# A change to a kernel

A Trainium2 kernel in raw Bass. Each change is traced through the code before it is run; then its result is given, and at the end why.

## The inputs

From the reference program:

~~~python
D_MODEL = 1024
BATCH = 1
SEQ = 512
DEPTH = 1
NORM_EPS = 1e-6
NEG_INF = -1e30
TOP_BONUS = 1e9
NUM_BUCKETS = 32
T5_MAX_DISTANCE = 128
NSA_HEADS = 8
NSA_KV_GROUPS = 2
NSA_HEAD_DIM = 64
CMP_LEN = 32
CMP_STRIDE = 16
SEL_BLOCK = 64
SEL_TOPK = 16
WINDOW = 512
NSA_Q_BLOCK = 128
NSA_WIDTH = NSA_HEADS * NSA_HEAD_DIM
NSA_KV_WIDTH = NSA_KV_GROUPS * NSA_HEAD_DIM
N_NSA_BRANCH = 3
GLA_HEADS = 4
GLA_KEY_DIM = 64
GLA_VAL_DIM = 128
GLA_GATE_RANK = 16
GLA_GATE_TAU = 16.0
GLA_CHUNK = 64
MOBA_HEADS = 8
MOBA_HEAD_DIM = 64
MOBA_BLOCK = 256
MOBA_TOPK = 3
MOBA_Q_BLOCK = 32
MOBA_WIDTH = MOBA_HEADS * MOBA_HEAD_DIM
N_BRANCHES = 3
FFN_HIDDEN = ((8 * D_MODEL + 3 * 256 - 1) // (3 * 256)) * 256
D_IN = sum(SPLIT_SIZES)
kernel_name = 'hybrid_nsa_gla_moba_block'
_drawn_inputs = setup_inputs
def setup_inputs(seed: int = 0) -> dict:
    key = jax.random.key(seed)
    ks = jax.random.split(key, 22)
    L, dk = DEPTH, NSA_HEAD_DIM
    def nrm(k, shape, scale):
        return jax.random.normal(k, shape, jnp.float32) * scale
    return {
        'x': nrm(ks[0], (BATCH, SEQ, D_MODEL), 1.0),
        'rel_bias': nrm(ks[1], (NUM_BUCKETS, NSA_HEADS + MOBA_HEADS), 0.2),
        'norm_mix_pre': 1.0 + nrm(ks[2], (L, D_MODEL), 0.02),
        'norm_mix_post': 1.0 + nrm(ks[3], (L, D_MODEL), 0.02),
        'norm_ffn_pre': 1.0 + nrm(ks[4], (L, D_MODEL), 0.02),
        'norm_ffn_post': 1.0 + nrm(ks[5], (L, D_MODEL), 0.02),
        'w_in': nrm(ks[6], (L, D_MODEL, D_IN), D_MODEL ** -0.5),
        'nsa_pe_k': nrm(ks[7], (L, CMP_LEN, dk), 0.1),
        'nsa_pe_v': nrm(ks[8], (L, CMP_LEN, dk), 0.1),
        'nsa_cmp_k_w1': nrm(ks[9], (L, CMP_LEN * dk, dk), (CMP_LEN * dk) ** -0.5),
        'nsa_cmp_k_w2': nrm(ks[10], (L, dk, dk), dk ** -0.5),
        'nsa_cmp_v_w1': nrm(ks[11], (L, CMP_LEN * dk, dk), (CMP_LEN * dk) ** -0.5),
        'nsa_cmp_v_w2': nrm(ks[12], (L, dk, dk), dk ** -0.5),
        'gla_gate_w2': nrm(ks[13], (L, GLA_GATE_RANK, GLA_HEADS * GLA_KEY_DIM), GLA_GATE_RANK ** -0.5),
        'gla_gate_b': nrm(ks[14], (L, GLA_HEADS * GLA_KEY_DIM), 0.1),
        'gla_norm': 1.0 + nrm(ks[15], (L, GLA_VAL_DIM), 0.02),
        'w_branch_a': nrm(ks[16], (L, NSA_WIDTH, D_MODEL), NSA_WIDTH ** -0.5),
        'w_branch_b': nrm(ks[17], (L, GLA_HEADS * GLA_VAL_DIM, D_MODEL), (GLA_HEADS * GLA_VAL_DIM) ** -0.5),
        'w_branch_c': nrm(ks[18], (L, MOBA_WIDTH, D_MODEL), MOBA_WIDTH ** -0.5),
        'w_out': nrm(ks[19], (L, D_MODEL, D_MODEL), D_MODEL ** -0.5),
        'w_ffn_in': nrm(ks[20], (L, D_MODEL, 2 * FFN_HIDDEN), D_MODEL ** -0.5),
        'w_ffn_out': nrm(ks[21], (L, FFN_HIDDEN, D_MODEL), FFN_HIDDEN ** -0.5),
    }
def setup_inputs(seed=0):
    import zlib
    import numpy as np
    out = dict(_drawn_inputs(seed))
    spreads = {}
    factors = {'norm_mix_post': 3.635,
     'norm_ffn_pre': 3.462,
     'norm_ffn_post': 16.234,
     'nsa_pe_k': 34.768,
     'gla_norm': 3.809,
     'rel_bias': 2.716,
     'nsa_pe_v': 4.48}
    for name, (base, spread) in spreads.items():
        noise = np.random.default_rng([zlib.crc32(name.encode()), seed]).standard_normal(out[name].shape)
        drawn = base * np.exp(spread * noise) if base else spread * noise
        out[name] = jnp.asarray(drawn.astype(out[name].dtype))
    for name, factor in factors.items():
        out[name] = (out[name] * factor).astype(out[name].dtype)
    return out
~~~

## The kernel

This version passes the check below. Parts that the changes do not touch are left out, as marked.

~~~python
from contextlib import ExitStack
import numpy as np
import concourse.bass as bass
from concourse import mybir
F32 = mybir.dt.float32
F32R = mybir.dt.float32r
BF16 = mybir.dt.bfloat16
U16 = mybir.dt.uint16
U8 = mybir.dt.uint8
ALU = mybir.AluOpType
ACT = mybir.ActivationFunctionType
AX = mybir.AxisListType
P = 128
SEQ, D = 512, 1024
NT = SEQ // P
KD = D // P
# ... lines 17 to 22 left out
A_Q, A_KC, A_VC, A_KS, A_VS, A_KW, A_VW, A_G = 0, 512, 640, 768, 896, 1024, 1152, 1280
B_Q, B_K, B_V, B_R, B_LR = 1304, 1560, 1816, 2328, 2840
C_Q, C_K, C_V, M_G = 2856, 3368, 3880, 4392
STRAIGHT = ([("nx", j) for j in range(3)] + [("bq", 0), ("bq", 1), ("bk", 0), ("bk", 1)]
            + [("bv", j) for j in range(4)] + [("br", j) for j in range(4)]
            + [("kc", 0), ("vc", 0), ("w1k", 0), ("w1v", 0), ("ks", 0), ("kw", 0), ("aq", 0), ("aq", 1)]
            + [("aq", 2), ("aq", 3)]
            + [("cq", j) for j in range(4)] + [("cv", j) for j in range(4)] + [("ck", j) for j in range(4)])
C_MERGE = len(STRAIGHT)
N_GATES = 3 * KD
C_GATE = C_MERGE
C_BR = C_GATE + N_GATES
C_OUT = C_BR + N_GATES // 2
C_FIN = C_OUT + 8
C_FOUT = C_FIN + 2 * NF
N_CHUNKS = C_FOUT + NF
F_PLAIN = 4
C_SEVEN = C_FIN + 2 * F_PLAIN
N_SEVEN = C_FOUT - C_SEVEN
N_PAIRS = N_SEVEN // 2
OPERANDS = ("a11", "s1", "a12", "s2", "s4", "s3", "a22")
N_OPERANDS = len(OPERANDS) * N_PAIRS
RING = 10
XT_PART = (0, 1, 2, 2, 3, 3, 4, 4)
PRODUCTS = ([(0, 0), (0, 1), (1, 0), (1, 1), (2, 0), (2, 1), (0, 2), (1, 2), (2, 2)]
            + [(n, b) for n in range(3, KD) for b in range(3)])
PRODUCT_BANKS = (0, 1, 6, 7, 2, 3)
ADDS_BEFORE = [sum(b > 0 for _, b in PRODUCTS[:s]) for s in range(N_GATES)]
OUT_ORDER = [(0, 0), (0, 1), (1, 0), (1, 1), (3, 0), (2, 1), (2, 0), (3, 1)]
NX_K, NX_W = ((0, 1), (2, 3, 4), (5, 6, 7)), 2 * P + 40
# ... lines 53 to 59 stand in the diff
S_REL, S_BACK = S_CK2, S_CV2
D_BACK, D_CMP, D_NEAR, N_CMP = 527, 1008, 384, 56
NEAR_AT = 10
WARM = 15
def bucket_of(distance):
    n = np.maximum(distance, 1).astype(np.float32)
    large = 16 + (np.log(n / np.float32(16)) / np.float32(np.log(8.0)) * 16).astype(np.int32)
    return np.where(distance < 16, distance, np.minimum(large, 31))
BUCKET_FROM = [int(np.nonzero(bucket_of(np.arange(256)) == b)[0][0]) for b in range(16, 32)]
GELU_1 = 2 * (2 / np.pi) ** 0.5
GELU_3 = GELU_1 * 0.044715
SBUF_BASE = 16512
KX_PARTS = [(odd, g) for odd in range(2) for g in range(2)]
LEVELS = [64, 32, 16, 8, 4, 2, 1]
def single_bank_chunks():
    index = {}
    for c, (kind, j) in enumerate(STRAIGHT):
        if kind not in ("bv", "br", "nx", "cv"):
            index[c] = len(index)
    return index
SINGLE = single_bank_chunks()
TM_USE = {"nx": 0, "bv": 1, "br": 2, "ot": 3, "cv": 5}
AUX = (["rr", "lrT", "z0", "z1", "bT0", "bT1"] + [f"lv{l}_{t}" for l in range(7) for t in range(2)]
       + ["lv7", "cmp", "cbias"])
C_O = STRAIGHT.index(("kc", 0))
AUX_AT = {name: i for i, name in enumerate(AUX)}
TILE_ORDER = (3, 2, 1, 0)
N_HEADS = 16
PASSES = [(br, n) for n in range(8) for br in ("s", "w")] + [("m", n) for n in range(8, N_HEADS)]
UNITS = [(br, n, i) for br, n in PASSES for i in TILE_ORDER]
N_NSA = 64
T_LAG, PV_LAG = 6, 8
STEPS = len(UNITS) + PV_LAG + 6
# ... lines 93 to 96 left out
LAST_OF = {head_units(n)[1]: n for n in range(N_HEADS)}
UNITS_PER_GATE = len(UNITS) // N_GATES
assert UNITS_PER_GATE * N_GATES == len(UNITS) and UNITS_PER_GATE == 4
# ... lines 100 to 110 left out
def program(nc, wpack, small_d, rows_d, mask_d, x_d, xt_d, pre_d, out_d):
    ctx = ExitStack()
    with ctx:
# ... lines 114 to 150 left out
        gate_dram = nc.dram_tensor("gate_logits", (N_GATES, P, SEQ), F32, kind="Internal").ap()
# ... lines 152 to 238 left out
        w_lo_pool, w_lo_dve = sem("w_lo_pool"), sem("w_lo_dve")
# ... lines 240 to 268 left out
        ob_out, ob_back = sem("ob_out"), sem("ob_back")
        v_hi = sem("v_hi")
        ak_swap = sem("ak_swap")
        ck_swap = [sem("ck_swap0"), sem("ck_swap1")]
        band_in = [sem("band_in0"), sem("band_in1")]
        bias_far, s_full, s_max, s_exp = sem("bias_far"), sem("s_full"), sem("s_max"), sem("s_exp")
        s_rcp, s_prob, t_full, pv_done = sem("s_rcp"), sem("s_prob"), sem("t_full"), sem("pv_done")
        t_hi, t_lo = sem("t_hi"), sem("t_lo")
        head_part, head_sum = sem("head_part"), sem("head_sum")
        head_hi, head_lo = sem("head_hi"), sem("head_lo")
        gl_copied, p_full = sem("gl_copied"), sem("p_full")
        gl_stored = [sem("gl_stored0"), sem("gl_stored1")]
        gl_read = [sem(f"gl_read{i}") for i in range(4)]
        d_sig, d_free, d_acc, d_mh, d_ml = sem("d_sig"), sem("d_free"), sem("d_acc"), sem("d_mh"), sem("d_ml")
        y_weighted, z_weighted = sem("y_weighted"), sem("z_weighted")
        y_full, y_sq, y_ms, y_rstd, x1_ready = sem("y_full"), sem("y_sq"), sem("y_ms"), sem("y_rstd"), sem("x1_ready")
        x_sq, x_ms, x_rstd, n_ready, n_T = sem("x_sq"), sem("x_ms"), sem("x_rstd"), sem("n_ready"), sem("n_T")
        n_hi, n_lo = sem("n_hi"), sem("n_lo")
        f_sig, f_free, a_hi, a_lo = sem("f_sig"), sem("f_free"), sem("a_hi"), sem("a_lo")
        z_full, z_sq, z_ms, z_rstd, out_ready = (sem("z_full"), sem("z_sq"), sem("z_ms"), sem("z_rstd"),
                                                 sem("out_ready"))
        tx_sum, tx_hi, tx_lo = sem("tx_sum"), sem("tx_hi"), sem("tx_lo")
        op_sum, op_hi, op_lo, op_used = sem("op_sum"), sem("op_hi"), sem("op_lo"), sem("op_used")
        part_out = sem("part_out")
        x_out = [sem("x_out_act"), sem("x_out_dve")]
        y_out, z_out_, c22_out = sem("y_out"), sem("z_out"), sem("c22_out")
        g_sig = sem("g_sig")
        block = ctx.enter_context(nc.Block())
        def landed(eng, slot, turn):
            eng.wait_ge(w_in[slot], 16 * (turn + 1))
# ... lines 299 to 305 stand in the diff
        def raw_free(eng, c):
            if C_SEVEN <= c < C_FOUT:
                eng.wait_ge(op_lo, len(OPERANDS) * ((c - C_SEVEN) // 2 + 1))
            else:
                eng.wait_ge(w_hi, count(c) + 1)
                lo_split(eng, c)
        def operand_slot(eng, o):
            if o >= RING:
                eng.wait_ge(op_used, used_at(o - RING))
            else:
                eng.wait_ge(w_used, C_FIN + 4 if o < 6 else C_SEVEN)
        def operand_raw(p, name):
            c = C_SEVEN + 2 * p + (name[1] == "2")
            cols = slice(512 * (name[2] == "2"), 512 * (name[2] == "2") + 512)
            return raw[:, c % RAW_SLOTS, cols], c
        def operand_in(eng, c):
            landed(eng, c % RAW_SLOTS, c // RAW_SLOTS)
        def seven_bank(p, i):
            return bank[3 * (p % 2) + i][:, 0:256]
        def width_of(c):
            return NX_W * len(NX_K[c]) if c < len(NX_K) else CHUNK
        def split_weights(c):
            return extra.get(c) or (wh[:, c % SPLIT_SLOTS, :], wl[:, c % SPLIT_SLOTS, :])
        def slot_free(eng, c):
            if c < N_FIRST:
                return
            if c in (C_OUT + 4, C_OUT + 5, C_FIN, C_FIN + 1):
                eng.wait_ge(pv_done, len(UNITS))
            elif c in (C_FIN + 2, C_FIN + 3):
                eng.wait_ge(d_ml, KD)
            elif c in (C_OUT + 6, C_OUT + 7):
                eng.wait_ge(w_used, c - 3)
            elif c in (C_FIN + 4, C_FIN + 5):
                eng.wait_ge(w_used, C_OUT + 8)
            elif c in (N_CHUNKS - 2, N_CHUNKS - 1):
                eng.wait_ge(op_used, N_OPERANDS)
                eng.wait_ge(f_free, NF + 2)
            elif c in (C_FOUT, C_FOUT + 1):
# ... lines 344 to 391 left out
        def probs(u):
            i = UNITS[u][2]
            return sc[:, u // 4 % 3, P_AT[i]:P_AT[i] + P * (i + 1)]
        def stat_of(u, k):
            i = UNITS[u][2]
            return ast[:, u // 4 % 3, k, i:i + 1]
        def far_bias(eng, n):
            h = head_column(n)
            eng.tensor_copy(fullb[:, n % 2, 0:256], small[:, S_FAR + h:S_FAR + h + 1].broadcast_to([P, 256])).then_inc(bias_far, 1)
# ... lines 401 to 427 left out
        def attention_act(sa, hi):
            sa.wait_ge(near_out, 32)
            for u in range(STEPS):
                if u < len(UNITS):
                    sa.wait_ge(s_max, u + 1)
                    sa.activation(probs(u), probs(u), ACT.Exp, bias=stat_of(u, 0), scale=-1.0,
                                  accum_out=stat_of(u, 1)).then_inc(s_exp, 1)
                v = u - T_LAG
                if 0 <= v < len(UNITS):
# ... lines 437 to 441 left out
                n = LAST_OF.get(u - PV_LAG - 1)
# ... lines 443 to 448 left out
                n = LAST_OF.get(u - PV_LAG - 2)
# ... lines 450 to 455 left out
                if u % 4 == 1 and 0 <= u // 4 - 1 < N_GATES + 2:
                    f = u // 4 - 1
                    if f < N_GATES:
                        sa.wait_ge(w_used, C_GATE + f + 1)
# ... lines 460 to 462 left out
                    hi(C_GATE + f + 2)
# ... lines 464 to 470 left out
        def compressed_scores(ve, link):
# ... lines 472 to 483 left out
            ve.tensor_tensor(pcs[:, :, :], pcs[:, :, :], cst[:, 0, :].unsqueeze(2).broadcast_to([P, 32, 32]),
                             ALU.subtract).then_inc(cs_sub, 1)
        def compressed_probs(ve, link):
# ... lines 487 to 491 left out
            link(ve.tensor_tensor(cst[:, 3, :].rearrange("p (t h) -> p t h", t=NT),
                                  cst[:, 2, :].rearrange("p (t h) -> p t h", t=NT),
                                  gate[:, :, :].rearrange("p t (h b) -> p t h b", b=3)[:, :, :, 0], ALU.mult))
            ve.wait_ge(ob_out, 32)
            for g in range(2):
                for copy in range(2):
                    at_ = 64 * g + 32 * copy
                    ve.tensor_tensor(pcs2[:, :, :, at_:at_ + 32],
                                     pcs[:, :, :].rearrange("p (t g q) n -> p q t g n", t=NT, g=2)[:, :, :, g, :],
                                     cst[:, 3, :].rearrange("p (t g q) -> p q t g", t=NT, g=2)[:, :, :, g:g + 1]
                                     .broadcast_to([P, 4, NT, 32]), ALU.mult).then_inc(cs_prob, 1)
        def compressed_low(ve, pair):
            ve.wait_ge(cs_T, pair + 1)
            for g in range(2):
                rows = slice(64 * g + 32, 64 * g + 64)
                ve.tensor_tensor(pcT[pair][rows, :], bank[6 + pair % 2][rows, :], pcT[pair][rows, :].bitcast(F32),
                                 ALU.subtract).then_inc(cs_lo, 1)
        def attention_dve(ve, link, lo, stacked_low):
            ve.wait_ge(ob_out, 32)
            ve.wait_ge(near_out, 32)
            for u in range(STEPS):
                if u < len(UNITS):
                    k = UNITS[u][1]
                    n = P * (UNITS[u][2] + 1)
                    ve.wait_ge(s_full, u + 1)
                    if u % 4 == 0 and u >= 12:
                        ve.wait_ge(t_full, u - 8)
                    if u in FIRST_OF:
                        ve.wait_ge(bias_far, k + 1)
                        ve.wait_ge(band_in[k % 2], 16 * (k // 2 + 1))
                    ve.tensor_tensor_reduce(probs(u), score_bank(u)[:, 0:n], fullb[:, k % 2, 512 - n:512],
# ... lines 523 to 530 stand in the diff
                H = u // 4 - 1
                if u % 4 == 0 and 0 <= H < len(PASSES):
                    br, n = PASSES[H]
                    mine = ast[:, H % 3, :, :]
                    ve.wait_ge(s_exp, 4 * H + 4)
                    if H >= 3:
                        ve.wait_ge(s_prob, 4 * (H - 2))
                    if br == "m":
                        ve.reciprocal(mine[:, 2, :], mine[:, 1, :]).then_inc(s_rcp, 1)
                    else:
# ... lines 541 to 546 stand in the diff
                    ve.wait_ge(t_hi, v + 1)
                    ve.tensor_tensor(ptl[v % 3][:, 0:n], bank[2 + v % 2][:, 0:n], pth[v % 3][:, 0:n].bitcast(F32),
                                     ALU.subtract).then_inc(t_lo, 1)
                n = LAST_OF.get(u - PV_LAG - 2)
                if n is not None:
# ... lines 552 to 558 stand in the diff
            aux_out(te, "cbias")
            single_out(te, slot_of("aq", 3))
            single_out(te, slot_of("aq", 2))
            for t in range(NT):
                te.wait_ge(tm_free[t], 4)
                for h in range(8):
                    g, p = h // 4, h % 4
                    last = mm(bank[t][:, 64 * h:64 * h + 64], aqs[:, 2 * p + g, P * t:P * t + P],
                              ckc[:, :, 32 * g:32 * g + 32], start=True, stop=True)
                last.then_inc(cs_full, 1)
        def compressed_transposes(te, pairs):
            te.wait_ge(cs_prob, 4)
            for pair in pairs:
                if pair >= 2:
                    te.wait_ge(cs_lo, 2 * (pair - 1))
                for t in range(NT):
                    last = te.transpose(bank[6 + pair % 2][:, t * P:t * P + P], pcs2[:, pair, t, :], ident[:, :])
                last.then_inc(cs_tr, 1)
        def branch_part(te, three, s, ks):
            b = PRODUCTS[s][1]
            c, part, out = C_BR + s // 2, s % 2, bank[PRODUCT_BANKS[s % 6]]
            xh, xl = [(oa[:, :, 0, :], oa[:, :, 1, :]), (ob2[:, 0, :, :], ob2[:, 1, :, :]),
                      (oc[:, :, 0, :], oc[:, :, 1, :])][b]
            if ks[0] == 0:
                if part == 0:
                    te.wait_ge(w_hi, c + 1)
                    lo_split(te, c)
                if s == 0:
                    te.wait_ge(head_lo, 8)
                if s == 1:
                    te.wait_ge(ob_back, 32)
                if s < 2:
                    te.wait_ge(s_max, len(UNITS) - 1 + s)
                elif s < 4:
                    te.wait_ge(gl_copied, N_GATES - 3 + s)
                elif s < 6:
                    te.wait_ge(t_lo, len(UNITS))
# ... lines 596 to 605 left out
        def attention_pe(te, mm, three):
# ... lines 607 to 610 left out
            for u in range(STEPS):
                if u < len(UNITS):
                    br, n, i = UNITS[u]
# ... lines 614 to 622 left out
                if 0 <= v < len(UNITS):
                    j, H = 3 - v % 4, v // 4
                    te.wait_ge(s_prob, v + 1)
# ... lines 626 to 632 left out
                if 0 <= v < len(UNITS):
# ... lines 634 to 651 left out
                if u < len(UNITS):
                    f, r = divmod(u, UNITS_PER_GATE)
                    c = C_GATE + f
# ... lines 655 to 664 left out
                elif u < len(UNITS) + PV_LAG:
                    s, half = divmod(u - len(UNITS), 2)
                    branch_part(te, three, s, (2 * half, 2 * half + 1))
        @block.sync
        def _(sp):
# ... lines 670 to 705 left out
            for c in range(N_FIRST, C_GATE + RAW_SLOTS):
# ... lines 707 to 732 left out
            for u in range(STEPS):
                n = LAST_OF.get(u - 1)
# ... lines 735 to 742 left out
                if u % 4 == 3 and u // 4 < N_GATES:
                    fetch(C_GATE + u // 4 + RAW_SLOTS)
                f = u // 4 - 1
                if u % 4 == 2 and 0 <= f < N_GATES:
# ... lines 747 to 757 left out
            first = C_BR + RAW_SLOTS
            for stored_half in gl_stored:
                sp.wait_ge(stored_half, 16 * N_GATES // 2)
            sp.wait_ge(s_full, len(UNITS))
            sp.wait_ge(s_max, len(UNITS))
            sp.wait_ge(pv_done, len(UNITS))
            for j in range(N_GATES // 2):
                if first + j < C_OUT:
                    fetch(first + j)
                elif first + j < C_OUT + RAW_SLOTS:
                    fetch(first + j)
                for f in (2 * j + 4, 2 * j + 5):
                    if f < N_GATES:
# ... lines 771 to 774 left out
                elif 4 + NT <= j < 6 + NT:
# ... lines 776 to 782 left out
                cols = slice(0, D) if t < NT - 1 else slice(0, 512)
                sp.wait_ge(out_ready, t + 1)
                sp.dma_start(out_d[0, t * P:(t + 1) * P, cols], x1[:, t, cols]).then_inc(stored, 16)
            sp.wait_ge(stored, 16 * (NT + 1))
        @block.gpsimd
        def _(pool):
            pool.memset(ident[:, :], 0.0).then_inc(zeros_ready, 1)
            pool.memset(tri[:, :], 1.0 / 16).then_inc(zeros_ready, 1)
            pool.memset(minus_half[:, :], -0.5).then_inc(zeros_ready, 1)
            pool.memset(flip[:, :], 0.0).then_inc(zeros_ready, 1)
            pool.wait_ge(zeros_ready, 4)
            pool.affine_select(out=ident[:, :], in_=ident[:, :], compare_op=ALU.not_equal, fill=1.0, base=0,
                               pattern=[[-1, P]], channel_multiplier=1).then_inc(const_ready, 1)
            pool.affine_select(out=tri[:, :], in_=tri[:, :], compare_op=ALU.is_ge, fill=0.0, base=0,
                               pattern=[[1, P]], channel_multiplier=-1).then_inc(const_ready, 1)
            pool.memset(attnT[:, :, :, :], 0.0).then_inc(const_ready, 1)
            pool.wait_ge(const_ready, 3)
            pool.affine_select(out=flip[:, :], in_=flip[:, :], compare_op=ALU.not_equal, fill=1.0, base=1 - 2 * N_CMP,
                               pattern=[[1, 2 * N_CMP]], channel_multiplier=1).then_inc(flip_ready, 1)
            pool.wait_ge(flip_ready, 1)
            pool.wait_ge(xw_lo, KD)
            pool.memset(qblock[:, :, :, :, :], 0.0).then_inc(const_ready, 1)
            for t in range(NT):
                pool.wait_ge(ms_ready, t + 1)
                pool.tensor_tensor(stat[:, 4 + t:5 + t], stat[:, t:t + 1], minus_half[:, 0:1], ALU.pow).then_inc(rstd_ready, 1)
            def lo(c):
                s, b = c % RAW_SLOTS, c % SPLIT_SLOTS
                n = width_of(c)
                landed(pool, s, c // RAW_SLOTS)
# ... lines 812 to 827 stand in the diff
                    pool.memset(state[:, :, :, :], 0.0).then_inc(const_ready, 1)
                k = c - C_O
                if 0 <= k < NT:
# ... lines 831 to 842 stand in the diff
                pool.wait_ge(y_ms, t + 1)
                pool.tensor_tensor(stat[:, 8 + t:9 + t], stat[:, 4 + t:5 + t], minus_half[:, 0:1],
                                   ALU.pow).then_inc(y_rstd, 1)
            def x_power(t):
                pool.wait_ge(x_ms, t + 1)
                pool.tensor_tensor(stat[:, 24 + t:25 + t], stat[:, 20 + t:21 + t], minus_half[:, 0:1],
                                   ALU.pow).then_inc(x_rstd, 1)
            for t in range(NT):
                y_power(t)
                x_power(t)
            for t in range(NT):
                pool.wait_ge(z_ms, t + 1)
                pool.tensor_tensor(stat[:, 40 + t:41 + t], stat[:, 36 + t:37 + t], minus_half[:, 0:1],
                                   ALU.pow).then_inc(z_rstd, 1)
        @block.scalar
        def _(sa):
            sa.dma_start(pre[:, :], pre_d[:, :]).then_inc(pre_in, 16)
            sa.wait_ge(zeros_ready, 3)
            sa.activation(stat[:, 90:91], minus_half[:, 0:1], ACT.Copy)
            def hi(c):
                s = c % RAW_SLOTS
                n = width_of(c)
                landed(sa, s, c // RAW_SLOTS)
                if c >= SPLIT_SLOTS:
                    slot_free(sa, c)
                sa.activation(split_weights(c)[0][:, 0:n], raw[:, s, 0:n], ACT.Copy).then_inc(w_hi, 1)
            def input_hi(k):
                sa.wait_ge(xT_in[XT_PART[k]], 16 * XT_PART.count(XT_PART[k]))
                sa.activation(xwh[:, k, :], xT[:, k, :], ACT.Copy, scale=pre[:, k:k + 1]).then_inc(xw_hi, 1)
# ... lines 872 to 898 left out
            for c in range(len(NX_K) - 1, C_MERGE):
                kind, j = STRAIGHT[c]
                if kind == "nx":
                    sa.wait_ge(rstd_ready, NT)
                    for t in range(NT):
                        tile_done(sa, c, 0, t)
                        sa.activation(agx[:, t, :], bank[t][:, 2 * P:NX_W], ACT.Copy, scale=rstd(t)).then_inc(agx_ready, 1)
# ... lines 906 to 922 left out
                elif kind in ("ks", "kw", "aq", "cq", "ck"):
                    first, second, factor = stacked(kind, j)
                    for hi_, _, of in (first, second):
                        sa.activation(hi_, of(ps), ACT.Copy, scale=factor).then_inc(s_hi, 1)
                elif kind == "bv" and j == 3:
# ... lines 928 to 930 left out
                elif kind == "br" and j == 3:
# ... lines 932 to 934 left out
                elif kind == "nx":
                    for t in range(NT):
                        sa.activation(av[:, t, :, 0:64], bank[t][:, 0:256].rearrange("p (h d) -> p h d", d=64),
                                      ACT.Copy, scale=rstd(t)).then_inc(v_hi, 1)
                elif kind == "cv" and j == 3:
# ... lines 940 to 943 left out
                if c == 3:
# ... lines 945 to 948 left out
                    sa.activation(zz[:, 0, :], zz[:, 0, :], ACT.Exp, scale=-1.0).then_inc(softplus, 1)
                    sa.wait_ge(softplus, 2)
                    sa.activation(gate[:, :, :], agx[:, :, 16:40], ACT.Exp, scale=-1.0).then_inc(gate_exp, 1)
# ... lines 952 to 984 left out
                if c == NEAR_AT:
                    sa.wait_ge(near_ready, 18)
                    sa.dma_start(near_dram[:, 0:8, :],
                                 near[64:80, :].unsqueeze(1).broadcast_to([16, 8, D_NEAR])).then_inc(near_out, 16)
                if c == NEAR_AT + 3:
                    sa.wait_ge(near_out, 16)
                    sa.dma_start(near_dram[:, 8:P, :].rearrange("h (a b) d -> h a (b d)", b=8),
                                 near_dram[:, 0:8, :].rearrange("h (a b) d -> h a (b d)", b=8)
                                 .broadcast_to([16, P // 8 - 1, 8 * D_NEAR])).then_inc(near_out, 16)
                if c == C_O + 4:
                    for t in range(NT):
                        sa.wait_ge(ot_full, t + 1)
                        sa.activation(obh[:, :, P * t:P * t + P], bank[t][:, :].rearrange("p (h c) -> p h c", h=4),
                                      ACT.Copy, scale=small[:, S_GNORM:S_GNORM + 1]).then_inc(ot_hi, 1)
                    sa.wait_ge(hid_step, 1)
                    sa.activation(ghid[:, 3, :], ghid[:, 2, :], ACT.Exp, scale=-1.0).then_inc(hid_step, 1)
# ... lines 1001 to 1017 left out
            for s in range(N_GATES):
# ... lines 1019 to 1023 left out
                if s % 2 == 0 and s >= 4:
                    hi(C_BR + s // 2 + 2)
# ... lines 1026 to 1091 left out
            def act_hi(k):
# ... lines 1093 to 1095 left out
                elif k >= 2:
# ... lines 1097 to 1161 left out
        def _(ve):
# ... lines 1163 to 1167 left out
            def x_sum(t):
                ve.wait_ge(x_in[t], 16)
                link(ve.tensor_tensor_reduce(junk_dve[:, :], xs[:, t, :], xs[:, t, :], 1.0, 0.0, ALU.mult, ALU.add,
                                             stat[:, 12 + t:13 + t]))
            def x_average(t):
                if t:
                    ve.wait_ge(sq_act, t)
                ve.tensor_scalar(stat[:, t:t + 1], stat[:, 12 + t:13 + t], 1.0 / D, EPS, ALU.mult,
                                 ALU.add).then_inc(ms_ready, 1)
            def input_lo(k):
                ve.wait_ge(xw_hi, k + 1)
                ve.scalar_tensor_tensor(out=xwl[:, k, :], in0=xT[:, k, :], scalar=pre[:, k:k + 1],
                                        in1=xwh[:, k, :].bitcast(F32), op0=ALU.mult,
                                        op1=ALU.subtract).then_inc(xw_lo, 1)
            def normal(k):
                ve.scalar_tensor_tensor(out=xT[:, k, :], in0=xT[:, k, :], scalar=pre[:, k:k + 1], in1=rrow[:, :],
                                        op0=ALU.mult, op1=ALU.mult).then_inc(hn_ready, 1)
# ... lines 1185 to 1187 left out
            def lo(c):
                high, low = split_weights(c)
                ve.wait_ge(w_hi, count(c) + 1)
                n = width_of(c)
                ve.tensor_tensor(low[:, 0:n], raw[:, c % RAW_SLOTS, 0:n], high[:, 0:n].bitcast(F32),
                                 ALU.subtract).then_inc(w_lo_dve, 1)
# ... lines 1194 to 1197 left out
            lo(0)
            input_lo(1)
            input_lo(2)
            lo(1)
            for k in range(3, 6):
                input_lo(k)
            lo(2)
# ... lines 1205 to 1207 left out
            lo(3)
# ... lines 1209 to 1211 left out
            ve.tensor_copy(rb[:, :, :], stat[:, 4:8].unsqueeze(2).broadcast_to([P, NT, P])).then_inc(rb_ready, 1)
            ve.wait_ge(small_in, 16)
            def distance_bias():
                ve.memset(dist[64:72, 0:D_BACK], MASKED).then_inc(dist_ready, 1)
                ve.tensor_copy(dist[64:72, D_BACK:D_BACK + 16], small[64:72, S_REL:S_REL + 16]).then_inc(dist_ready, 1)
                for b, (first, end) in enumerate(zip(BUCKET_FROM, BUCKET_FROM[1:] + [D_CMP - D_BACK])):
                    ve.tensor_copy(dist[64:72, D_BACK + first:D_BACK + end],
                                   small[64:72, S_REL + 16 + b:S_REL + 17 + b].broadcast_to([8, end - first])
                                   ).then_inc(dist_ready, 1)
            def near_bias():
                ve.memset(near[64:80, 256:D_NEAR], MASKED).then_inc(near_ready, 1)
                ve.tensor_copy(near[64:80, 240:256], small[64:80, S_BACK:S_BACK + 16]).then_inc(near_ready, 1)
                for b, (first, end) in enumerate(zip(BUCKET_FROM, BUCKET_FROM[1:] + [256])):
                    ve.tensor_copy(near[64:80, 256 - end:256 - first],
                                   small[64:80, S_REL + 16 + b:S_REL + 17 + b].broadcast_to([16, end - first])
                                   ).then_inc(near_ready, 1)
            def gla_sub(l):
# ... lines 1229 to 1237 left out
                ref = b[:, :, 0, s - 1:s].broadcast_to([P, n, s])
                ve.tensor_tensor(z[:, :, 0, :], ref, b[:, :, 0, :], ALU.subtract).then_inc(e_ready, 1)
                ve.tensor_tensor(z[:, :, 1, :], b[:, :, 1, :], ref, ALU.subtract).then_inc(e_ready, 1)
            def gla_mul(l):
# ... lines 1242 to 1249 left out
                ve.tensor_tensor(z[:, :, 0, :], z[:, :, 0, :], level_view(gk[:, :], s)[:, :, 0, :],
                                 ALU.mult).then_inc(z_ready, 1)
                for odd in range(2):
                    rows = slice(64 * odd, 64 * odd + 64)
                    later = "p (g n u s) -> p g n u s"
                    ve.tensor_tensor(qblock[rows, l % 2, :, odd, :].rearrange("p g (n s) -> p g n s", s=s),
                                     zz[rows, l % 2, :].rearrange(later, g=8, u=2, s=s)[:, :, :, 1, :],
                                     gq[rows, :].rearrange(later, g=8, u=2, s=s)[:, :, :, 1, :],
                                     ALU.mult).then_inc(z_ready, 1)
            def gla_pick(l):
                s = LEVELS[l]
                for t in range(2):
# ... lines 1262 to 1268 left out
                    ve.copy_predicated(later[:, :, :, 1, :],
                                       below[:, :, 1, :].unsqueeze(1).broadcast_to([P, 8, 64 // s, s]),
                                       aux_bank(f"lv{l}_{t}")[:, :].rearrange("p (h n s) -> p h n s", h=8, s=s)
                                       ).then_inc(aux_free[AUX_AT[f"lv{l}_{t}"] % 2], 1)
            def gla_pick_own():
# ... lines 1274 to 1276 left out
                ve.copy_predicated(attnT[:, :, :, :].rearrange("p t h c -> p (t h) c"),
                                   lmask[:, 7:8, :].broadcast_to([P, 16, P]),
                                   aux_bank("lv7")[:, 0:16].unsqueeze(2).broadcast_to([P, 16, P])
                                   ).then_inc(aux_free[AUX_AT["lv7"] % 2], 1)
            def stacked_low(c):
# ... lines 1282 to 1284 left out
                for half, (hi_, lo_, of) in enumerate((first, second)):
                    ve.wait_ge(s_hi, 8 + 2 * order.index((kind, j)) + half + 1)
                    ins = ve.scalar_tensor_tensor(out=lo_, in0=of(single_bank(c)), scalar=factor,
                                                  in1=hi_.bitcast(F32), op0=ALU.mult, op1=ALU.subtract)
# ... lines 1289 to 1297 left out
            for c in range(C_MERGE):
# ... lines 1299 to 1310 left out
                if c == 5:
                    lo(7)
                if kind == "bq":
                    ve.wait_ge(w_used, c + 1)
                    ve.scalar_tensor_tensor(out=gq[:, 512 * j:512 * j + 512], in0=ps[:, :], scalar=0.125,
                                            in1=rrow[:, :], op0=ALU.mult, op1=ALU.mult).then_inc(done, 1)
                elif kind == "bk":
                    ve.wait_ge(w_used, c + 1)
                    ve.tensor_tensor(gk[:, 512 * j:512 * j + 512], ps[:, :], rrow[:, :], ALU.mult).then_inc(done, 1)
                elif kind in ("kc", "vc"):
# ... lines 1321 to 1327 left out
                elif kind in ("ks", "kw", "aq", "cq", "ck") and c < C_MERGE - 1:
                    stacked_low(c)
                elif kind == "nx" and j == 2:
                    for t in range(NT):
                        ve.wait_ge(v_hi, t + 1)
                        ve.scalar_tensor_tensor(out=av[:, t, :, 64:128],
                                                in0=bank[t][:, 0:256].rearrange("p (h d) -> p h d", d=64),
                                                scalar=rstd(t), in1=av[:, t, :, 0:64].bitcast(F32), op0=ALU.mult,
                                                op1=ALU.subtract).then_inc(tm_free[t], 1)
                    lo(4)
                elif kind == "cv" and j == 3:
# ... lines 1339 to 1342 left out
                if c == 3:
                    for k in range(2):
                        aux_full(ve, f"z{k}")
                        ve.tensor_tensor(gz[:, 512 * k:512 * k + 512].rearrange("p (t n) -> p t n", t=2),
                                         aux_bank(f"z{k}")[:, :].rearrange("p (t n) -> p t n", t=2),
                                         small[:, S_GB:S_GB + 256].unsqueeze(1).broadcast_to([P, 2, 256]),
                                         ALU.add).then_inc(aux_free[AUX_AT[f"z{k}"] % 2], 1)
                    lo(5)
# ... lines 1351 to 1358 left out
                if c == 4:
                    lo(6)
# ... lines 1361 to 1371 left out
                if c == 6:
                    gla_mul(0)
                    lo(8)
                    for k in range(4, KD):
                        normal_lo(k)
                if 7 <= c < 13:
                    gla_sub(c - 6)
                    lo(c + 2)
                    gla_pick(c - 7)
                    gla_mul(c - 6)
                if c == 7:
                    b3 = bT[:, :].rearrange("p (n c) -> p n c", c=P)
                    ve.tensor_tensor(kd[:, :].rearrange("p (n c) -> p n c", c=P),
                                     b3[:, :, P - 1:P].broadcast_to([P, 8, P]), b3, ALU.subtract).then_inc(kd_sub, 1)
                if c == 9:
                    ve.wait_ge(kd_sub, 4)
                    ve.tensor_tensor(kd[:, :], kd[:, :], gk[:, :], ALU.mult).then_inc(kd_ready, 1)
                if c == 10:
                    ve.tensor_tensor(qb[:, :], qb[:, :], gq[:, :], ALU.mult).then_inc(kd_ready, 1)
                if c == 13:
                    ve.tensor_tensor(zz[:, 1, :], gq[:, :], gk[:, :], ALU.mult).then_inc(qk_ready, 1)
# ... lines 1393 to 1402 left out
                if 12 <= c < 15:
# ... lines 1404 to 1407 left out
                    for p in range(2):
                        for odd in range(2):
# ... lines 1410 to 1412 left out
                            else:
                                ins = ve.scalar_tensor_tensor(out=state[rows, t, p, cols], in0=state[rows, t - 1, p, cols],
                                                              scalar=ebl[rows, 4 * p + t:4 * p + t + 1],
                                                              in1=ps_s[rows, p, cols], op0=ALU.mult, op1=ALU.add)
                            ins.then_inc(st_out, 1)
                    ve.wait_ge(st_out, 4 * t + 4)
                if C_O <= c < C_O + NT:
# ... lines 1420 to 1423 left out
                    ve.tensor_scalar(stat[:, 16 + 4 * t:20 + 4 * t], stat[:, 64 + 4 * t:68 + 4 * t], 1.0 / 128, EPS,
                                     ALU.mult, ALU.add).then_inc(o_ms, 1)
# ... lines 1426 to 1430 left out
                    for h in range(4):
                        ins = ve.scalar_tensor_tensor(out=gr[:, t, P * h:P * h + P], in0=ps_o[:, P * h:P * h + P],
                                                      scalar=stat[:, 32 + 4 * t + h:33 + 4 * t + h],
                                                      in1=gr[:, t, P * h:P * h + P], op0=ALU.mult, op1=ALU.mult)
                    ins.then_inc(o_out, 1)
                if c == C_O + 4:
                    for t in range(NT):
                        ve.wait_ge(ot_hi, t + 1)
                        ve.scalar_tensor_tensor(out=obl[:, :, P * t:P * t + P],
                                                in0=bank[t][:, :].rearrange("p (h c) -> p h c", h=4),
                                                scalar=small[:, S_GNORM:S_GNORM + 1],
                                                in1=obh[:, :, P * t:P * t + P].bitcast(F32), op0=ALU.mult,
# ... lines 1443 to 1445 left out
                    link(ve.tensor_tensor(ghid[:, 1, :], ghid[:, 0, :], ghid[:, 0, :], ALU.mult))
                    link(ve.tensor_scalar(ghid[:, 1, :], ghid[:, 1, :], GELU_3, GELU_1, ALU.mult, ALU.add))
                    link(ve.tensor_tensor(ghid[:, 2, :], ghid[:, 1, :], ghid[:, 0, :], ALU.mult))
                    ve.tensor_scalar(ghid[:, 2, :], ghid[:, 2, :], -80.0, None, ALU.max).then_inc(hid_step, 1)
                    ve.wait_ge(hid_step, 2)
                    link(ve.tensor_scalar(ghid[:, 3, :], ghid[:, 3, :], 1.0, None, ALU.add))
                    link(ve.reciprocal(ghid[:, 3, :], ghid[:, 3, :]))
                    ve.tensor_tensor(ghid[:, 5, :], ghid[:, 3, :], ghid[:, 0, :], ALU.mult).then_inc(hid_step, 1)
                if c == C_O + 6:
                    aux_full(ve, "cmp")
                    ps_c = aux_bank("cmp")
                    link(ve.tensor_copy(ckc[0:64, 0, :], ps_c[0:64, 0:64]))
                    ve.tensor_copy(ckc[64:128, 1, :], ps_c[0:64, 0:64])
                    ve.tensor_tensor(ckc[64:128, 0, :], ps_c[0:64, 0:64], ckc[0:64, 0, :].bitcast(F32), ALU.subtract)
                    ve.tensor_tensor(ckc[0:64, 1, :], ps_c[0:64, 0:64], ckc[0:64, 0, :].bitcast(F32),
                                     ALU.subtract).then_inc(cmp_ready, 1)
                    for g in range(2):
                        for copy in range(2):
                            rows = slice(64 * g + 32 * copy, 64 * g + 32 * copy + 32)
                            values_c = ps_c[32 * g:32 * g + 32, 64:128]
                            link(ve.tensor_copy(cvv[g][rows, 0:64], values_c))
                            ve.tensor_tensor(cvv[g][rows, 64:128], values_c, cvv[g][rows, 0:64].bitcast(F32),
                                             ALU.subtract).then_inc(cmp_ready, 1)
                        other = slice(64 - 64 * g, 128 - 64 * g)
                        ve.tensor_tensor(cvv[g][other, :], ident[other, :], ident[other, :],
                                         ALU.subtract).then_inc(cmp_ready, 1)
                if c == FIRST_MOBA:
                    compressed_scores(ve, link)
                if c == FIRST_MOBA + 1:
                    compressed_probs(ve, link)
                if c in (CMP_BACK, CMP_BACK + 1):
                    for k in range(2):
                        compressed_low(ve, 2 * (c - CMP_BACK) + k)
                if c == FIRST_MOBA + 2:
# ... lines 1480 to 1487 stand in the diff
                m = mrg[:, n % 3, :]
                if s % 2 == 0 and s >= 4:
                    lo(C_BR + s // 2 + 2)
                ve.wait_ge(d_sig, s + 1)
                if s % 2 == 0:
                    ve.wait_ge(p_full, s // 2 + 1)
                else:
                    ve.wait_ge(w_used, C_BR + s // 2 + 1)
                if b > 0 and ADDS_BEFORE[s] > 0:
                    ve.wait_ge(d_acc, ADDS_BEFORE[s])
                if b == 0 and n >= 3:
                    ve.wait_ge(d_ml, n - 2)
                ve.tensor_tensor(m if b == 0 else prod[:, :], sig[:, s % 2, :], bank[PRODUCT_BANKS[s % 6]][:, :],
                                 ALU.mult).then_inc(d_free, 1)
                if b > 0:
                    ve.wait_ge(d_free, s + 1)
                    ve.tensor_tensor(m, m, prod[:, :], ALU.add).then_inc(d_acc, 1)
                if b == 2:
                    ve.wait_ge(d_mh, n + 1)
                    ve.tensor_tensor(mel[:, n, :], m, meh[:, n, :].bitcast(F32), ALU.subtract).then_inc(d_ml, 1)
            for m in range(2, 10):
                lo(C_OUT + m)
            def y_mean(t):
                ve.wait_ge(y_sq, 2 * t + 2)
                link(ve.tensor_tensor(stat[:, t:t + 1], stat[:, 48 + 2 * t:49 + 2 * t],
                                      stat[:, 49 + 2 * t:50 + 2 * t], ALU.add))
                ve.tensor_scalar(stat[:, 4 + t:5 + t], stat[:, t:t + 1], 1.0 / D, EPS, ALU.mult,
                                 ALU.add).then_inc(y_ms, 1)
            ve.wait_ge(xr_in, 16 * NT)
            ve.wait_ge(posts_in, 32)
            def weighted(t, half):
                ve.wait_ge(y_sq, 2 * t + half + 1)
                cols = slice(512 * half, 512 * half + 512)
                ve.tensor_tensor(x1[:, t, cols], bank[4 * (1 - half) + t][:, :], wpost[:, cols], ALU.mult).then_inc(y_weighted, 1)
            def residual(t):
                ve.wait_ge(y_rstd, t + 1)
                ve.wait_ge(y_weighted, 2 * t + 2)
                ve.scalar_tensor_tensor(out=x1[:, t, :], in0=x1[:, t, :], scalar=stat[:, 8 + t:9 + t],
                                        in1=xr[:, t, :], op0=ALU.mult, op1=ALU.add).then_inc(x1_ready, 1)
            def x_mean(t):
                ve.wait_ge(x_sq, t + 1)
                ve.tensor_scalar(stat[:, 20 + t:21 + t], stat[:, 28 + t:29 + t], 1.0 / D, EPS, ALU.mult,
                                 ALU.add).then_inc(x_ms, 1)
            def normalised(t):
                ve.wait_ge(x_rstd, t + 1)
                ve.wait_ge(x1_ready, t + 1)
                ve.scalar_tensor_tensor(out=xn[:, t % 2, :], in0=x1[:, t, :], scalar=stat[:, 24 + t:25 + t],
                                        in1=wfpre[:, :], op0=ALU.mult, op1=ALU.mult).then_inc(n_ready, 1)
            weighted(0, 0)
            for t in range(NT):
# ... lines 1538 to 1540 left out
                if t < 2:
                    lo(C_FIN + 2 + t)
                elif t == 2:
# ... lines 1544 to 1550 left out
            lo(C_FIN + 4)
            transposed_lo(ve, 3)
            lo(C_FIN + 5)
            ve.engine_nop().then_inc(f_free, 2)
            def plain(f):
# ... lines 1556 to 1558 left out
                ve.tensor_tensor(act[:, f, :], silu[:, f % 2, :], up[:, :], ALU.mult).then_inc(f_free, 1)
# ... lines 1560 to 1570 left out
            def operand_sum(p, name):
# ... lines 1572 to 1581 left out
                elif name == "s2":
                    ve.wait_ge(op_sum, 4 * p + 1)
                    ins = ve.tensor_tensor(out, ops[operand(p, "s1") % RING][:, :], a["a11"][0], ALU.subtract)
                elif name == "s4":
# ... lines 1586 to 1598 left out
            def joined(p, i):
# ... lines 1600 to 1605 left out
                elif i == 1:
# ... lines 1607 to 1614 left out
            def first_act(p):
# ... lines 1616 to 1619 left out
                ve.tensor_tensor(act[:, f, :], gated[:, 0, :], upper[:, 0:2, :].rearrange("p a n -> p (a n)"),
                                 ALU.mult).then_inc(f_free, 1)
            def second_act(p):
# ... lines 1623 to 1625 left out
                ve.tensor_tensor(act[:, f, 256:512], gated[:, 1, 256:512], upper[:, 2, :], ALU.mult)
            def last_act(p):
# ... lines 1628 to 1630 left out
                ve.tensor_tensor(act[:, f, 0:256], gated[:, 1, 0:256], seven_bank(p, 0), ALU.mult).then_inc(x_out[1], 1)
# ... lines 1632 to 1654 left out
            lo(C_FIN + 6)
# ... lines 1656 to 1662 left out
            lo(C_FIN + 7)
# ... lines 1664 to 1671 left out
            for p in range(N_PAIRS):
# ... lines 1673 to 1680 left out
                if p == N_PAIRS - 1:
                    act_lo(0)
                    lo(C_FOUT)
                    lo(C_FOUT + 1)
# ... lines 1685 to 1698 left out
            for k in range(2, 4):
                act_lo(k)
                lo(C_FOUT + k)
# ... lines 1702 to 1710 left out
            for k in range(20, NF):
                act_lo(k)
                lo(C_FOUT + k)
            def z_mean(t):
# ... lines 1715 to 1717 left out
                ve.tensor_scalar(stat[:, 36 + t:37 + t], stat[:, t:t + 1], 1.0 / D, EPS, ALU.mult,
                                 ALU.add).then_inc(z_ms, 1)
            def z_weight(t, half):
                ve.wait_ge(z_sq, 2 * t + half + 1)
                cols = slice(512 * half, 512 * half + 512)
                ve.tensor_tensor(xn[:, t % 2, cols], bank[4 * half + t][:, :], wfpost[:, cols], ALU.mult).then_inc(z_weighted, 1)
            def z_out(t, cols):
                ve.wait_ge(z_rstd, t + 1)
                ve.wait_ge(z_weighted, 2 * t + 2)
                ve.scalar_tensor_tensor(out=x1[:, t, cols], in0=xn[:, t % 2, cols], scalar=stat[:, 40 + t:41 + t],
                                        in1=x1[:, t, cols], op0=ALU.mult, op1=ALU.add).then_inc(out_ready, 1)
            ve.wait_ge(posts_in, 48)
            z_weight(0, 0)
            for t in range(NT):
# ... lines 1732 to 1738 left out
                elif t == NT - 2:
# ... lines 1740 to 1746 left out
        def _(te):
# ... lines 1748 to 1833 left out
            def chunk(c):
# ... lines 1835 to 1844 left out
                elif kind in ("w1k", "w1v"):
# ... lines 1846 to 1854 left out
                elif (kind, j) == ("bq", 0):
# ... lines 1856 to 1866 left out
                elif kind in ("bq", "bk"):
# ... lines 1868 to 1871 left out
            for c in range(len(NX_K), C_MERGE):
# ... lines 1873 to 1963 left out
            for s in range(PV_LAG // 2, N_GATES):
# ... lines 1965 to 1991 left out
            for m in range(4):
# ... lines 1993 to 1995 left out
                for t in range(NT):
                    if m < 2 and t == 2:
                        te.wait_ge(d_free, N_GATES - 2 + 2 * m)
# ... lines 1999 to 2047 left out
            for p in range(N_PAIRS):
                if p == 0:
                    te.wait_ge(f_free, F_PLAIN + 1)
                elif p == 1:
# ... lines 2052 to 2105 left out
            with te.Fori(0, 4) as i:
                for k in range(2, 6):
                    te.wait_ge(w_hi, i * 4 + count(C_FOUT + k) + 1)
                    te.wait_ge(w_lo_dve, i * 4 + count(C_FOUT + k) + 1 - C_POOL)
# ... lines 2110 to 2137 left out
def pack_weights(a):
# ... lines 2139 to 2145 left out
    for kind, j in STRAIGHT:
# ... lines 2147 to 2151 left out
        elif kind in cols:
            at, n = cols[kind]
            out.append(tiles(w[:, at + n * j:at + n * j + n]))
        elif kind == "aq":
            out.append(tiles(np.concatenate([w[:, 64 * j:64 * j + 64], w[:, 64 * (j + 4):64 * (j + 4) + 64]], 1)))
        elif kind in ("bv", "br", "cv"):
# ... lines 2158 to 2198 left out
def kernel(**inputs):
# ... lines 2200 to 2202 left out
    rows = np.stack([np.broadcast_to(a[n][0], (P, D)) for n in
# ... lines 2204 to 2215 left out
~~~

## The check

Each version is built for the chip and then run in the instruction-level simulator with its race detector on. The run must end, and the outputs must be finite and agree with the reference within bounds. A version can fail by a data race, a semaphore race, a deadlock, NaN or inf, wrong values, a read of memory that it has not written, or a refusal by the build. The simulator fills memory that was never written with NaN and refuses most reads of bytes that still belong to an earlier tile. The race detector takes semaphore waits and drains, with what follows from them, as order. Queue order serves between TensorE's matmuls and transposes, except in the row-tile case below; on another engine it does not order a compute instruction's write after an earlier compute instruction's read, whatever the distance. It also counts as data races, when nothing orders them, two engines on one PSUM bank and 32-partition quadrant, reads included; two matmuls from different row tiles of one tiling mode into one bank and quadrant; and two Pool instructions in which different Q7 cores both read or both write the same 16 partitions, the cores being counted from each operand's start partition. A wait on an engine's compute instruction covers its earlier compute instructions. Most reads of SBUF or PSUM bytes last written under another tensor's name are refused, padding included.

## Change 1, to the kernel above

~~~diff
--- before.py
+++ after.py
@@ -53,7 +53,7 @@
 NX_OF = {k: (j, k - ks[0]) for j, ks in enumerate(NX_K) for k in ks}
 N_FIRST = len(NX_K) + 1
 N_EARLY = len(NX_K) + 12
-C_POOL = C_MERGE - N_EARLY
+C_POOL = C_BR - N_EARLY
 FIRST_MOBA = STRAIGHT.index(("cq", 0))
 CMP_BACK = FIRST_MOBA + 4
 S_GNORM, S_GB, S_W2, S_FAR, S_PEK, S_PEV, S_CK2, S_CV2, S_END = 0, 1, 257, 513, 529, 561, 593, 657, 721
@@ -299,7 +299,7 @@
         def lo_split(eng, c):
             if c < N_EARLY:
                 eng.wait_ge(w_lo_dve, c + 1)
-            elif c < C_MERGE:
+            elif c < C_BR:
                 eng.wait_ge(w_lo_pool, c + 1 - N_EARLY)
             else:
                 eng.wait_ge(w_lo_dve, count(c) + 1 - C_POOL)
@@ -523,8 +523,6 @@
                                             -1.0, 3e38, ALU.add, ALU.min, stat_of(u, 0)).then_inc(s_max, 1)
                     if u == 0:
                         stacked_low(C_MERGE - 1)
-                    if u == 1:
-                        lo(C_GATE + 1)
                     if u in FIRST_OF and 1 <= k < N_HEADS - 1:
                         ve.wait_ge(s_max, u)
                         far_bias(ve, k + 1)
@@ -541,6 +539,10 @@
                         g = 3 * head_column(n) + (1 if br == "s" else 2)
                         link(ve.reciprocal(mine[:, 3, :], mine[:, 1, :]))
                         ve.tensor_tensor(mine[:, 2, :], mine[:, 3, :], gate[:, :, g], ALU.mult).then_inc(s_rcp, 1)
+                v = u - 4
+                if 0 <= v < len(UNITS):
+                    ve.wait_ge(s_rcp, v // 4 + 1)
+                    ve.tensor_scalar(probs(v), probs(v), stat_of(v, 2), None, ALU.mult).then_inc(s_prob, 1)
                 v = u - T_LAG - 1
                 if 0 <= v < len(UNITS):
                     n = P * (v % 4 + 1)
@@ -552,7 +554,7 @@
                     part = head_rows(n)[0]
                     ve.wait_ge(head_part, n + 1)
                     ve.tensor_tensor(part, output_bank(n)[0:64, :], part, ALU.add).then_inc(head_sum, 1)
-                if u % 4 == 2 and 0 <= u // 4 - 1 < N_GATES + 2:
+                if u % 4 == 2 and N_GATES <= u // 4 + 1 < N_GATES + 2:
                     lo(C_GATE + u // 4 + 1)
         def compressed_scores_pe(te, mm):
             te.wait_ge(cmp_ready, 7)
@@ -812,16 +814,12 @@
                 pool.wait_ge(w_hi, c + 1)
                 pool.tensor_tensor(wl[:, b, 0:n], raw[:, s, 0:n], wh[:, b, 0:n].bitcast(F32),
                                    ALU.subtract).then_inc(w_lo_pool, 1)
-            def scale(u):
-                n = P * (UNITS[u][2] + 1)
-                pool.wait_ge(s_rcp, u // 4 + 1)
-                pool.tensor_tensor(probs(u), probs(u), stat_of(u, 2).broadcast_to([P, n]), ALU.mult).then_inc(s_prob, 1)
             def head_low(n):
                 part, hi_, lo_ = head_rows(n)
                 pool.wait_ge(head_hi, n + 1)
                 pool.tensor_tensor(lo_, part, hi_.bitcast(F32), ALU.subtract).then_inc(head_lo, 1)
             for c in range(C_MERGE):
-                if N_EARLY <= c + 2 < C_MERGE:
+                if N_EARLY <= c + 2:
                     lo(c + 2)
                 if c == 6:
                     pool.wait_ge(h_lo, KD)
@@ -831,12 +829,12 @@
                     pool.wait_ge(o_ms, k + 1)
                     pool.tensor_tensor(stat[:, 32 + 4 * k:36 + 4 * k], stat[:, 16 + 4 * k:20 + 4 * k],
                                        minus_half[:, 0:4], ALU.pow).then_inc(o_rstd, 1)
-            for u in range(len(UNITS) + 8):
-                if u < len(UNITS):
-                    scale(u)
-                n = LAST_OF.get(u - 8)
+            for u in range(len(UNITS) + 12):
+                if u % 4 == 2 and 2 <= u // 4 + 1 < N_GATES:
+                    lo(C_GATE + u // 4 + 1)
+                n = LAST_OF.get(u - 11)
                 if n is not None:
-                    pool.wait_ge(s_prob, min(u + 1, len(UNITS)))
+                    pool.wait_ge(w_lo_pool, min(C_GATE + u // 4 + 1, C_BR - 1) + 1 - N_EARLY)
                     head_low(n)
                     pool.wait_ge(head_lo, n + 1)
             def y_power(t):
@@ -1480,8 +1478,6 @@
                     ve.wait_ge(cmp_ready, 7)
                     far_bias(ve, 0)
                     far_bias(ve, 1)
-                if c + 2 == C_MERGE:
-                    lo(c + 2)
             attention_dve(ve, link, lo, stacked_low)
             for s in range(N_GATES):
                 n, b = PRODUCTS[s]
~~~

### Trace

1. Hunks in order.
   - Constants: `C_POOL` changes from `C_MERGE - N_EARLY` to `C_BR - N_EARLY`.
   - `lo_split`: the Pool range now ends at `C_BR` (`w_lo_pool` against `w_lo_dve`).
   - `attention_dve`, first part: `lo(C_GATE + 1)` at u == 1 is dropped.
   - `attention_dve`, second part: DVE now scales `probs(v)`, v = u - 4, incrementing `s_prob`.
   - `attention_dve`, last part: the condition for `lo(C_GATE + u // 4 + 1)` is narrowed.
   - Pool: `scale` is removed, and `lo(c + 2)` runs to c = 36.
   - Pool attention loop: now runs `lo` of gate chunks and `head_low` at lag 11, with a `w_lo_pool` wait in place of an `s_prob` wait.
   - DVE straight loop: `lo(C_MERGE)` is dropped.

2. Constants. STRAIGHT has 3+2+2+4+4+8+2+4+4+4 = 37 entries, so C_MERGE = C_GATE = 37. N_GATES = 24, C_BR = 61, C_OUT = 73, C_FIN = 81, C_SEVEN = 89. FFN_HIDDEN is 2816, and with NF = 22 blocks of 128, C_FOUT = 125. N_EARLY = 15. C_POOL goes from 22 to 46. There are 24 passes, 96 units, and STEPS = 96+8+6 = 110.

3. Does Pool produce exactly 46 low parts? The straight loop runs `lo(c + 2)` for c = 13..36, giving chunks 15..38. The attention loop has `2 <= u // 4 + 1 < N_GATES`, so u//4 = 1..22 gives chunks 39..60. Chunks 15..60 number 46, in ascending order. `w_lo_pool, c + 1 - N_EARLY` therefore names the right increment for each of them. This closes.

4. Is a Pool gate low part early enough? ACT runs `hi(C_GATE + f + 2)` at u = 4f+5, and Pool runs the same chunk at u = 4f+6. PE takes gate f from u = 4f. Chunk 39 (f = 2) is made around u = 6 and used from u = 8. Pool waits `w_hi, c + 1`, and ACT's `slot_free` precedes that `hi`, so overwriting `wl` follows the slot's release. This closes.

5. DVE scaling. At u = 4H+4 the reciprocal part waits `s_exp, 4 * H + 4` and increments `s_rcp` to H+1. The new op then handles v = 4H and waits `s_rcp, v // 4 + 1` = H+1. The same-engine read after write of the [P,1] scalar, which the Trainium skill's VectorE page says is stale without a semaphore, has that wait. The exp data is covered by `s_exp`. For u = 4 it is v = 0; middle u = 50 gives v = 46, `s_rcp` >= 12, made at u = 48; the last is u = 99, v = 95, `s_rcp` >= 24, made at u = 96.

6. Can `mine[:, 2, :]` be rewritten under an unfinished scaling? At H the slot is that of H-3, whose last scaling is unit 4H-9, `s_prob` = 4H-8. The line `ve.wait_ge(s_prob, 4 * (H - 2))` is exactly that. Overwriting `probs(u)` for u % 4 == 0 waits `t_full, u - 8`, past unit u-9, and `t_full` follows PE's `s_prob` wait. Operands are SBUF fp32 with a per-partition scalar, legal on VectorE. This closes.

7. Does the move create a cycle? PE at step u needs `s_prob` for unit u-6, issued by DVE at step u-2. DVE at u-2 needs `s_full` u-1, produced by PE at step u-2. PE supplies it before the request, so there is no cycle.

8. Pool `head_low`. A head's last unit is 4k+3, so u = 4k+14 and u % 4 == 2. The wait on `w_lo_pool` names the chunk just issued at that u, or chunk 60 at the end. `head_low` itself waits `head_hi, n + 1`. The last n comes at u = 106, inside range(108). This closes.

9. Does DVE still make every low part from 61 on? Old condition: `0 <= u // 4 - 1 < N_GATES + 2`, u//4 = 1..26, chunks 39..64. The merge loop then starts `lo(C_BR + s // 2 + 2)` at s = 4, chunk 65. The new condition is `N_GATES <= u // 4 + 1 < N_GATES + 2`, so u//4 + 1 is 24 or 25: u = 94 gives `lo(61)`, u = 98 gives `lo(62)`. At u = 102 the value is 26, and at u = 106 it is 27; both fail. So are `lo(63)` and `lo(64)` made elsewhere? Pool stops at 60. The DVE merge loop gives 65..74, then `for m in range(2, 10)` gives 75..82. Nobody makes 63 and 64, though ACT still runs `hi(63)` and `hi(64)` at u = 101 and 105.

10. Effect on the counts. `lo_split(c)` for c >= 61 waits `w_lo_dve` >= count(c) + 1 - 46. For c = 61 that is 16: 15 early plus `lo(61)`. For c = 63 it is 18, but the 18th increment is now `lo(65)`. Every later chunk c up to 86 is waited for with the increment of c+2.

11. Does PE stall at s = 4? `branch_part` waits 18. DVE issues `lo(65)` at its own s = 4, after products 0..3, which PE has made. `hi(65)` needs its slot; SPLIT_SLOTS is left out. With three or more slots it depends only on chunks up to 62, and PE proceeds with an old chunk's low part for 63 and 64. With two slots it waits on 63 itself and stops. In the surviving case the stale low part is an ordered read of initialised data, hence wrong numbers without a race. Raw refetches wait for a later increment than before, which is stricter.

12. Does the shift of two ever run out? Before C_FOUT, DVE makes 15 + 28 - 2 = 41 increments through `lo(C_FIN + 7)`, chunk 88. `lo_split(87)` needs 88 - 46 = 42 and `lo_split(88)` needs 43. The next DVE increment is `lo(C_FOUT)`, placed in the pair loop under `p == N_PAIRS - 1` (p = 17). The earlier pairs need raw chunks whose refetch passes `raw_free` for 87 and 88, and products from PE, which must take the plain chunks first. Part of PE's and SP's code there is left out, but `raw_free` is printed and needs 42 before chunk 87's raw slot is reused. DVE cannot get to p = 17 without those fetches.

13. Independently of that, DVE's final total is two short of `count(C_FOUT + 21) + 1 - C_POOL`. The printed form `count(C_FOUT + k) + 1 - C_POOL`, applied to the last two chunks, has no increment to meet it.

14. Weighing. The Pool/DVE swap of scaling and gate splits is ordered. The certain fault is the range that drops `lo(63)` and `lo(64)`. It first makes stale low parts usable, but the missing two increments then stop PE, SP and DVE in the FFN at the latest. Since the run never ends, the values are not compared. The forecast is a deadlock, with wrong values as the less likely label.

Verdict before the run: it deadlocks (chance of passing: 3 in 100).

### Result

The version deadlocked.

~~~text
DeadlockException: Deadlock detected!
simulate(): machine quiescent with 19 timeline(s) still parked — deadlock:
  core 0 I-1047: parked on SemWait { wait: SyncWait { sync_type: semaphore, id: 223, ant_name: Some("y_ms"), wait_mode: sem_ge_imm, wait_value: Some(1), wait_reg: None }, receive_overhead_ns: 35 }
  core 0 I-2126: parked on SemWait { wait: SyncWait { sync_type: semaphore, id: 116, ant_name: Some("w_used"), wait_mode: sem_ge_imm, wait_value: Some(64), wait_reg: None }, receive_overhead_ns: 8 }
  core 0 I-4368: parked on SemWait { wait: SyncWait { sync_type: semaphore, id: 113, ant_name: Some("w_hi"), wait_mode: sem_ge_imm, wait_value: Some(66), wait_reg: None }, receive_overhead_ns: 7 }
[cut]
~~~

## Trying a fix

Steps 9 and 11 of the trace found this fault, step 11 in its two-slot case. The `w_hi` wait for 66 fits DVE's `lo(65)`, and the `w_used` wait for 64 likely belongs to ACT's `hi(65)`. Pool's `y_ms` wait for 1 is merely downstream. `lo(63)` and `lo(64)` must return.

~~~diff
--- before.py
+++ after.py
@@ -555,5 +555,5 @@
                     ve.wait_ge(head_part, n + 1)
                     ve.tensor_tensor(part, output_bank(n)[0:64, :], part, ALU.add).then_inc(head_sum, 1)
-                if u % 4 == 2 and N_GATES <= u // 4 + 1 < N_GATES + 2:
+                if u % 4 == 2 and N_GATES <= u // 4 + 1 < N_GATES + 4:
                     lo(C_GATE + u // 4 + 1)
         def compressed_scores_pe(te, mm):
~~~

DVE now issues `lo(61)` to `lo(64)` at u = 94, 98, 102 and 106, each after ACT's `hi` one step earlier, and the merge loop follows with 65. The counts behind `C_POOL` = 46 then agree to the end. These calls stand where they stood in the passing kernel. The remaining risk is a race or a mismatched count in left-out lines that the deadlock hid; the printed waits of the scaling and of `head_low` close. Chance of passing: 86 in 100.

The patched version passed the check.

The run confirms that the calls for chunks 63 and 64 close the fault and that the left-out lines hide no second one that the check sees; the patched version was not run on a chip. The patch cures the fault and gives up nothing of the change: the scaling stays on DVE and the gate splits on Pool. That `w_used` 64 belongs to ACT's `hi(65)` rests on left-out lines of `slot_free`, and the try says likely.

## Why change 1 failed

The deciding rule comes from the code: a wait for a count needs increments that some instruction issues, and an increment that stands behind the blocked wait cannot supply it. The same semaphore cycle would hang a chip (not run). The kernel before the change was protected by `0 <= u // 4 - 1 < N_GATES + 2`, whose last chunk met the first one of the merge loop.

The trace in hindsight. Step 9 decided it, and step 10 gave the count that PE lacks. In step 14, "It first makes stale low parts usable" is false. Its "in the FFN at the latest" holds as a bound, but the run stopped earlier, at s = 4 of the merge, before any product used chunk 63. Step 11 named this stop as its two-slot case, but left it open because SPLIT_SLOTS is not printed. Step 12's block at chunk 87 was never reached and rests partly on left-out PE and SP code. Steps 12 and 13 follow from the same two missing increments, which the patched version restores.

To carry over. When the chunks of one counted semaphore are divided anew between two engines, list every chunk each loop makes, through the last trip, and check that the ranges meet the next loop's first chunk. At a gap, follow the slot wait of the next producer before assuming that a later increment can stand in.
